# Convolution module, two squared-ReLU feed-forwards and two-kind attention over 256 tokens

A Trainium2 kernel in Tile, and a series of changes to it. Each change is traced through the code, then its result is given.

The kernel walks a list of 368 steps, each with one weight unit that SyncE loads into `raw` and that ScalarE with GpSimd or VectorE splits into `hi` and `lo` parts; loads and splits run a few steps ahead of the matmuls. Steps 0 to 31 are the gated convolution, 32 to 47 its output projection, 48 to 175 the first feed-forward, 176 to 239 the attention mixer, and 240 to 367 the second feed-forward. After each step `run_pending` lowers the counts of deferred functions and emits those that fall due, in list order. Matmul results live in two `ps2` slots of two PSUM banks and four `ps1` slots of one bank, and the residual stays in `res`. Tile derives waits from the order of the code, which is written under `with tc.manual_schedule():`.

## The inputs

The reference program's inputs, by name, type and shape:

~~~text
x: float32 [1, 256, 2048]
norm_mix_g: float32 [1, 2048]
norm_ffn_g: float32 [1, 2048]
final_norm_g: float32 [2048]
conv_w_pw1: float32 [1, 2048, 4096]
conv_b_pw1: float32 [1, 4096]
conv_w_dw: float32 [1, 31, 2048]
conv_b_dw: float32 [1, 2048]
conv_ln_g: float32 [1, 2048]
conv_ln_b: float32 [1, 2048]
conv_w_pw2: float32 [1, 2048, 2048]
conv_b_pw2: float32 [1, 2048]
na_w_qkv: float32 [0, 2048, 6144]
na_b_qkv: float32 [0, 6144]
na_rpb: float32 [0, 16, 15, 31]
na_w_o: float32 [0, 2048, 2048]
na_b_o: float32 [0, 2048]
ffn_w_up: float32 [1, 2048, 8192]
ffn_w_down: float32 [1, 8192, 2048]
g_attn_2: float32 [1, 2048]
w_in_2: float32 [1, 2048, 6152]
b_f_2: float32 [1, 8]
g_out_sb_2: float32 [1, 1024]
g_out_fox_2: float32 [1, 1024]
w_out_2: float32 [1, 2048, 2048]
g_mlp_2: float32 [1, 2048]
w_up_2: float32 [1, 2048, 8192]
w_down_2: float32 [1, 8192, 2048]
g_final_2: float32 [2048]
~~~

## The kernel

This version passes the check below.

~~~python
from contextlib import ExitStack
import concourse.bass as bass
import concourse.tile as tile
from concourse import mybir
from concourse._compat import with_exitstack
from concourse.masks import make_identity
F32 = mybir.dt.float32
F32R = mybir.dt.float32r
AF = mybir.ActivationFunctionType
ALU = mybir.AluOpType
AX = mybir.AxisListType
PSUM = bass.MemoryType.PSUM
P = 128
T = 256
D = 2048
FF = 8192
KT = 31
PAD = 15
NB = 16
HD = 128
EPS1 = 1e-5
EPS2 = 1e-6
NEG = -3.0e38
N_PE = 4
N_PE_LAST = (10, 15)
LOADS = 3
SPLITS = 2
@with_exitstack
def kernel_body(
    ctx, tc, x, norm_mix_g, norm_ffn_g, final_norm_g, w_pw1, b_pw1, w_dw, b_dw,
    ln_g, ln_b, w_pw2, b_pw2, ffn_up, ffn_down, g_attn, w_in, b_f, g_out_sb,
    g_out_fox, w_out, g_mlp, w_up2, w_down2, g_final, out,
):
    nc = tc.nc
    x, out = x[0], out[0]
    norm_mix_g, norm_ffn_g, g_attn, g_mlp = (a[0] for a in (norm_mix_g, norm_ffn_g, g_attn, g_mlp))
    w_pw1, b_pw1, w_dw, b_dw, ln_g, ln_b, w_pw2, b_pw2 = (
        a[0] for a in (w_pw1, b_pw1, w_dw, b_dw, ln_g, ln_b, w_pw2, b_pw2))
    ffn_up, ffn_down, w_in, w_out, w_up2, w_down2 = (
        a[0] for a in (ffn_up, ffn_down, w_in, w_out, w_up2, w_down2))
    g_out_sb, g_out_fox = g_out_sb[0], g_out_fox[0]
    const = ctx.enter_context(tc.tile_pool(name="const", bufs=1))
    wpool = ctx.enter_context(tc.tile_pool(name="wpool", bufs=3))
    xpool = ctx.enter_context(tc.tile_pool(name="xpool", bufs=7))
    work = ctx.enter_context(tc.tile_pool(name="work", bufs=6))
    small = ctx.enter_context(tc.tile_pool(name="small", bufs=2))
    psum = ctx.enter_context(tc.tile_pool(name="psum", bufs=2, space=PSUM))
    def ps2(shape, name):
        return psum.tile(shape, F32, tag="ps2", name=name, bufs=2)
    def ps1(shape, name):
        return psum.tile(shape, F32, tag="ps1", name=name, bufs=4)
    def wk(shape, name):
        return work.tile(shape, F32, tag="wk", name=name)
    def xt_tile(name):
        return xpool.tile([P, 4, 2, T], F32R, tag="xt", name=name)
    state = {}
    ident = const.tile([P, P], F32, name="ident")
    ones = const.tile([P, P], F32, name="ones")
    ones_c = const.tile([P, P], F32, name="ones_c")
    fmask = const.tile([P, 3, P], F32, name="fmask")
    smask = const.tile([P, 3, P], F32, name="smask")
    tri = const.tile([P, P], F32, name="tri")
    col = const.tile([P, 4], F32, name="col")
    vt = const.tile([P, 176], F32, name="vt")
    wd = const.tile([P, NB, 32], F32, name="wd")
    bf16c = const.tile([16, 1], F32, name="bf16c")
    gcomb = const.tile([P, NB], F32, name="gcomb")
    res = const.tile([P, 2, D], F32, name="res")
    one_c, eps1_c, eps2_c, zero_c = (col[:, i:i + 1] for i in range(4))
    G_MIX, G_FFN, G_ATTN, G_MLP, G_FIN, B_DW, LN_G, LN_B = (16 * i for i in range(8))
    B_PW1, G_SB, G_FOX = 128, 160, 168
    def vcol(base, i):
        return vt[:, base + i:base + i + 1]
    def bcast_rows(v, name):
        t = xpool.tile([P, D], F32, tag="xt", name=name)
        nc.scalar.dma_start(out=t, in_=bass.AP(tensor=v.tensor, offset=v.offset, ap=[[0, P], [1, D]]))
        return t
    steps = []
    def unit_std(w, r0, c0):
        return ([(4, 512, 0, w[r0:r0 + 512, c0:c0 + 512])], "v")
    raws, parts = {}, {}
    def load(i):
        srcs, lo = steps[i][0]
        raw = wpool.tile([P, D], F32, tag="raw", name=f"raw{i}")
        for k, width, off, ap in srcs:
            dst = raw.rearrange("p (k c) -> p k c", k=k)
            n = ap.shape[1]
            nc.sync.dma_start(out=dst[:, :, off:off + n], in_=ap.rearrange("(k p) c -> p k c", p=P))
        raws[i] = raw
    def split(i):
        srcs, eng = steps[i][0]
        raw = raws.pop(i)
        hi = wpool.tile([P, D], F32R, tag="hi", name=f"hi{i}")
        lo = wpool.tile([P, D], F32R, tag="lo", name=f"lo{i}")
        nc.scalar.copy(hi, raw)
        e = nc.gpsimd if eng == "p" else nc.vector
        e.tensor_tensor(out=lo, in0=raw, in1=hi.bitcast(F32), op=ALU.subtract)
        k = srcs[0][0]
        parts[i] = (hi.rearrange("p (k c) -> p k c", k=k), lo.rearrange("p (k c) -> p k c", k=k))
    pending = []
    def defer(n, fn):
        pending.append([n, fn])
    def step(unit, fn):
        steps.append((unit, fn))
    def run_pending():
        for e in pending:
            e[0] -= 1
        while True:
            for j, e in enumerate(pending):
                if e[0] <= 0:
                    pending.pop(j)
                    e[1]()
                    break
            else:
                return
    def emit_all():
        nl = ns = 0
        for i, (unit, fn) in enumerate(steps):
            while nl < min(len(steps), i + LOADS + SPLITS):
                load(nl)
                nl += 1
                if ns < nl - LOADS:
                    split(ns)
                    ns += 1
            while ns < min(len(steps), i + SPLITS + 1):
                split(ns)
                ns += 1
            hi, lo = parts.pop(i)
            fn(hi, lo)
            run_pending()
        while pending:
            run_pending()
    mm = nc.tensor.matmul
    def split_act(src, hi, lo):
        nc.scalar.copy(hi, src)
        nc.vector.tensor_tensor(out=lo, in0=src, in1=hi.bitcast(F32), op=ALU.subtract)
    def transpose_chunk(src, h, c, gain, dst):
        pt = ps1([P, 4, P], f"pt{h}{c}")
        for k in range(4):
            nc.tensor.transpose(pt[:, k, :], src[:, k * P:(k + 1) * P], ident)
        xf = wk([P, 4, P], "xf")
        g = gain[:, 4 * c:4 * c + 4].unsqueeze(2).to_broadcast([P, 4, P])
        nc.vector.tensor_tensor(out=xf, in0=pt, in1=g, op=ALU.mult)
        split_act(xf, dst[:, :, 0, h * P:(h + 1) * P], dst[:, :, 1, h * P:(h + 1) * P])
    def newton(r, a, t):
        nc.vector.tensor_tensor(out=t, in0=r, in1=r, op=ALU.mult)
        nc.vector.tensor_tensor(out=t, in0=t, in1=a, op=ALU.mult)
        nc.vector.tensor_scalar(out=t, in0=t, scalar1=-0.5, scalar2=1.5, op0=ALU.mult, op1=ALU.add)
        nc.vector.tensor_tensor(out=r, in0=r, in1=t, op=ALU.mult)
    def rstd_of(ss, eps, name):
        a = small.tile([P, 2], F32, tag="rs_a", name="rs_a")
        t = small.tile([P, 2], F32, tag="rs_t", name="rs_t")
        r = small.tile([P, 2], F32, tag=name, name=name)
        nc.vector.tensor_reduce(out=a, in_=ss, axis=AX.X, op=ALU.add)
        nc.vector.tensor_scalar(out=a, in0=a, scalar1=1.0 / D, scalar2=eps, op0=ALU.mult, op1=ALU.add)
        nc.scalar.activation(out=t, in_=a, func=AF.Ln)
        nc.scalar.activation(out=r, in_=t, func=AF.Exp, scale=-0.5)
        newton(r, a, t)
        return r
    def sumsq(ss, h, c):
        junk = wk([P, 512], "junk")
        nc.scalar.activation(out=junk, in_=res[:, h, c * 512:(c + 1) * 512], func=AF.Square,
                             accum_out=ss[:, h, c:c + 1])
    def new_ss(name):
        return small.tile([P, 2, 4], F32, tag="ss", name=name, bufs=2)
    def ws_unit(ps, hi, lo, xt, kq, m0=0, nm=4):
        for m in range(nm):
            for k in range(4):
                wh, wl = hi[:, k, m * P:(m + 1) * P], lo[:, k, m * P:(m + 1) * P]
                o = ps[m]
                last = kq == 3 and k == 3
                if last:
                    mm(o[:, 0:T], wl, xt[:, k, 0, :], start=False, stop=False, skip_group_check=True)
                mm(o, wh, xt[:, k, :, :], start=(kq == 0 and k == 0), stop=last)
                if not last:
                    mm(o[:, 0:T], wl, xt[:, k, 0, :], start=False, stop=False, skip_group_check=True)
    def xs_unit(ps, hi, lo, xt, first, last):
        for h in range(2):
            tok = slice(h * P, (h + 1) * P)
            for k in range(4):
                xh, xl = xt[:, k, 0, tok], xt[:, k, 1, tok]
                mm(ps[h], xh, hi[:, k, :], start=(first and k == 0), stop=False)
                mm(ps[h], xh, lo[:, k, :], start=False, stop=False)
                mm(ps[h], xl, hi[:, k, :], start=False, stop=(last and k == 3))
    s1 = ExitStack()
    p1 = s1.enter_context(tc.tile_pool(name="stage1", bufs=1))
    def prologue():
        for h in range(2):
            for j in range(2):
                nc.sync.dma_start(out=res[:, h, j * 1024:(j + 1) * 1024],
                                  in_=x[h * P:(h + 1) * P, j * 1024:(j + 1) * 1024])
        make_identity(nc, ident)
        nc.vector.memset(col[:, 0:1], 1.0)
        nc.vector.memset(col[:, 1:2], EPS1)
        nc.vector.memset(col[:, 2:3], EPS2)
        nc.vector.memset(col[:, 3:4], 0.0)
        nc.vector.memset(ones, 1.0)
        va = wk([P, P], "va")
        vb = wk([P, P], "vb")
        for i, g in enumerate((norm_mix_g, norm_ffn_g, g_attn, g_mlp, final_norm_g, b_dw, ln_g, ln_b)):
            nc.scalar.dma_start(out=va[16 * i:16 * i + 16, :], in_=g.rearrange("(k p) -> k p", p=P))
        nc.scalar.dma_start(out=vb[0:32, :], in_=b_pw1.rearrange("(k p) -> k p", p=P))
        nc.scalar.dma_start(out=vb[32:40, :], in_=g_out_sb.rearrange("(k p) -> k p", p=P))
        nc.scalar.dma_start(out=vb[40:48, :], in_=g_out_fox.rearrange("(k p) -> k p", p=P))
        wdr = wpool.tile([P, D], F32, tag="raw", name="wdr")[0:KT, :]
        nc.scalar.dma_start(out=wdr, in_=w_dw)
        rowbc = bcast_rows(b_pw2, "bpw2")
        for j in range(2):
            nc.scalar.dma_start(out=bf16c[8 * j:8 * j + 8, :], in_=b_f.rearrange("o p -> p o"))
        ss0 = new_ss("ss0")
        for h in range(2):
            for c in range(4):
                sumsq(ss0, h, c)
        r = rstd_of(ss0, EPS1, "r0")
        pv = ps1([P, 512], "pv")
        nc.tensor.transpose(pv[:, 0:P], va, ident)
        nc.tensor.transpose(pv[:, P:176], vb[:48, :], ident[:48, :48])
        nc.scalar.copy(vt, pv[:, :176])
        xts = []
        for c in range(4):
            xt = xt_tile(f"xa{c}")
            xts.append(xt)
            for h in range(2):
                xn = wk([P, 512], "xn")
                src = res[:, h, c * 512:(c + 1) * 512]
                if h == 0:
                    nc.scalar.activation(out=xn, in_=src, func=AF.Copy, scale=r[:, h:h + 1])
                else:
                    nc.vector.tensor_scalar(out=xn, in0=src, scalar1=r[:, h:h + 1], scalar2=None, op0=ALU.mult)
                transpose_chunk(xn, h, c, vt[:, G_MIX:G_MIX + 16], xt)
        state["xa"] = xts
        pw = ps1([P, NB, 32], "pw")
        for cb in range(NB):
            nc.tensor.transpose(pw[:, cb, 0:KT], wdr[:, cb * P:(cb + 1) * P], ident[:KT, :KT])
        nc.vector.tensor_copy(wd[:, :, 0:KT], pw[:, :, 0:KT])
        for h in range(2):
            nc.gpsimd.tensor_tensor(out=res[:, h, :], in0=res[:, h, :], in1=rowbc, op=ALU.add)
        nc.gpsimd.memset(ones_c, 1.0 / 1024)
        nc.gpsimd.memset(fmask, 0.0)
        nc.gpsimd.memset(smask, 1.0)
        nc.gpsimd.memset(tri, -1.0)
        for b in (0, 2):
            nc.gpsimd.affine_select(out=fmask[:, b, :], in_=fmask[:, b, :], pattern=[[-1, P]],
                                    compare_op=ALU.is_ge, fill=NEG, base=0, channel_multiplier=1)
            nc.gpsimd.affine_select(out=smask[:, b, :], in_=smask[:, b, :], pattern=[[1, P]],
                                    compare_op=ALU.is_ge, fill=0.0, base=-1, channel_multiplier=-1)
        nc.gpsimd.affine_select(out=tri, in_=tri, pattern=[[-1, P]], compare_op=ALU.is_ge,
                                fill=0.0, base=0, channel_multiplier=1)
    xs_t = p1.tile([P, NB, T], F32, name="xs_t")
    u_t = [p1.tile([P, 2, T + 2 * PAD], F32, name=f"u{i}") for i in range(3)]
    acc0 = p1.tile([P, T], F32, name="acc0")
    acc1 = p1.tile([P, T], F32, name="acc1")
    acc2 = p1.tile([P, T], F32, name="acc2")
    s_bc = p1.tile([P, T], F32, name="s_bc")
    delta = p1.tile([P, T], F32, name="delta")
    lnr = p1.tile([P, T], F32, name="lnr")
    groups = [(2 * i, 2 * i + 1) for i in range(7)] + [(14,), (15,)]
    def glu(gi, ps):
        cbs = groups[gi]
        u = u_t[gi % 3]
        for i, cb in enumerate(cbs):
            sg = wk([P, T], "sg")
            nc.scalar.activation(out=sg, in_=ps[:, 2 + i, :], func=AF.Sigmoid, bias=vcol(B_PW1, 16 + cb))
            nc.vector.scalar_tensor_tensor(out=u[:, i, PAD:PAD + T], in0=ps[:, i, :], scalar=vcol(B_PW1, cb),
                                           in1=sg, op0=ALU.add, op1=ALU.mult)
    def diags(gi):
        cbs = groups[gi]
        n = N_PE if len(cbs) == 2 else N_PE_LAST[gi - 7]
        dg = []
        for i, cb in enumerate(cbs):
            for j in range(n):
                if len(dg) % 8 == 0:
                    t = p1.tile([P, 8, P], F32, tag="dg", name=f"dg{gi}", bufs=3)
                d = t[:, len(dg) % 8, :]
                nc.scalar.activation(out=d, in_=ident, func=AF.Copy, scale=wd[:, cb, j:j + 1])
                dg.append(d)
        return dg
    def stats(xs, last=False):
        sq = wk([P, T], "sq")
        nc.scalar.activation(out=sq, in_=xs, func=AF.Square)
        if not last:
            nc.gpsimd.tensor_tensor(out=acc1, in0=acc1, in1=xs, op=ALU.add)
            nc.gpsimd.tensor_tensor(out=acc2, in0=acc2, in1=sq, op=ALU.add)
        return sq
    def conv(gi):
        cbs = groups[gi]
        u = u_t[gi % 3]
        dg = state.pop(("dg", gi))
        ca = ps1([P, 2, T], f"ca{gi}")
        if len(cbs) == 2:
            n = N_PE
            for i in range(2):
                for j in range(n):
                    mm(ca[:, i, :], dg[i * n + j], u[:, i, j:j + T], start=(j == 0), stop=(j == n - 1))
            for j in range(n, KT):
                for i, cb in enumerate(cbs):
                    nc.vector.scalar_tensor_tensor(out=ca[:, i, :], in0=u[:, i, j:j + T],
                                                   scalar=wd[:, cb, j:j + 1], in1=ca[:, i, :],
                                                   op0=ALU.mult, op1=ALU.add)
            for i, cb in enumerate(cbs):
                v = xs_t[:, cb, :]
                if cb < 8:
                    nc.scalar.activation(out=v, in_=ca[:, i, :], func=AF.Identity, bias=vcol(B_DW, cb))
                    nc.gpsimd.tensor_tensor(out=acc0, in0=acc0, in1=v, op=ALU.add)
                else:
                    nc.vector.scalar_tensor_tensor(out=v, in0=ca[:, i, :], scalar=vcol(B_DW, cb), in1=s_bc,
                                                   op0=ALU.add, op1=ALU.subtract)
                    stats(v)
            if gi == 3:
                sp = ps1([P, T], "sp")
                mm(sp, ones_c, acc0, start=True, stop=True)
                nc.scalar.copy(s_bc, sp)
                nc.gpsimd.memset(ones_c, 1.0 / D)
                for cb in range(8):
                    nc.gpsimd.tensor_tensor(out=xs_t[:, cb, :], in0=xs_t[:, cb, :], in1=s_bc, op=ALU.subtract)
                    stats(xs_t[:, cb, :])
        else:
            cb = cbs[0]
            n = N_PE_LAST[gi - 7]
            for j in range(n):
                mm(ca[:, 0, :], dg[j], u[:, 0, j:j + T], start=(j == 0), stop=(j == n - 1))
            a = [wk([P, T], f"cv{i}") for i in range(2)]
            for j in range(n, KT):
                i = (j - n) % 2
                w = wd[:, cb, j:j + 1]
                src = u[:, 0, j:j + T]
                if j == n:
                    nc.vector.tensor_scalar(out=a[0], in0=src, scalar1=w, scalar2=vcol(B_DW, cb),
                                            op0=ALU.mult, op1=ALU.add)
                else:
                    nc.vector.scalar_tensor_tensor(out=a[i], in0=src, scalar=w, in1=s_bc if j == n + 1 else a[i],
                                                   op0=ALU.mult, op1=ALU.subtract if j == n + 1 else ALU.add)
            nc.vector.tensor_tensor(out=a[0], in0=a[0], in1=a[1], op=ALU.add)
            nc.vector.tensor_tensor(out=xs_t[:, cb, :], in0=ca[:, 0, :], in1=a[0], op=ALU.add)
            state["sq", cb] = stats(xs_t[:, cb, :], last=True)
    def layer_norm():
        e = ps1([P, 2, T], "lne")
        for i, rows in enumerate(((acc1, xs_t[:, 14, :], xs_t[:, 15, :]),
                                  (acc2, state.pop(("sq", 14)), state.pop(("sq", 15))))):
            for j, rr in enumerate(rows):
                mm(e[:, i, :], ones_c, rr, start=(j == 0), stop=(j == 2))
        nc.scalar.copy(delta, e[:, 0, :])
        a, t = wk([P, T], "ln_a"), wk([P, T], "ln_t")
        nc.vector.tensor_tensor(out=t, in0=delta, in1=delta, op=ALU.mult)
        nc.vector.scalar_tensor_tensor(out=a, in0=e[:, 1, :], scalar=EPS1, in1=t, op0=ALU.add, op1=ALU.subtract)
        nc.scalar.activation(out=t, in_=a, func=AF.Ln)
        nc.scalar.activation(out=lnr, in_=t, func=AF.Exp, scale=-0.5)
        newton(lnr, a, t)
        ys = [xt_tile(f"y{q}") for q in range(4)]
        for cb in range(NB):
            t = wk([P, T], "ln_x")
            nc.vector.tensor_tensor(out=t, in0=xs_t[:, cb, :], in1=delta, op=ALU.subtract)
            nc.vector.tensor_tensor(out=t, in0=t, in1=lnr, op=ALU.mult)
            y = wk([P, T], "ln_y")
            nc.scalar.activation(out=y, in_=t, func=AF.Silu, bias=vcol(LN_B, cb), scale=vcol(LN_G, cb))
            split_act(y, ys[cb // 4][:, cb % 4, 0, :], ys[cb // 4][:, cb % 4, 1, :])
        state["y"] = ys
    def stage1_group(gi):
        cbs = groups[gi]
        if len(cbs) == 2:
            for kq in range(4):
                c0 = cbs[0] * P
                unit = ([(4, 512, 0, w_pw1[kq * 512:(kq + 1) * 512, c0:c0 + 256]),
                         (4, 512, 256, w_pw1[kq * 512:(kq + 1) * 512, D + c0:D + c0 + 256])], "p")
                def fn(hi, lo, kq=kq):
                    if kq == 0:
                        state["pw1"] = ps2([P, 4, T], f"pw1_{gi}")
                        state["dg", gi] = diags(gi)
                    ps, xt = state["pw1"], state["xa"][kq]
                    for m in range(4):
                        for k in range(4):
                            wh, wl = hi[:, k, m * P:(m + 1) * P], lo[:, k, m * P:(m + 1) * P]
                            first = kq == 0 and k == 0
                            last = kq == 3 and k == 3
                            mm(ps[:, m, :], wh, xt[:, k, 0, :], start=first and m % 2 == 0, stop=False,
                               skip_group_check=True)
                            mm(ps[:, m, :], wh, xt[:, k, 1, :], start=False, stop=False, skip_group_check=True)
                            mm(ps[:, m, :], wl, xt[:, k, 0, :], start=False, stop=last, skip_group_check=True)
                    if kq == 3:
                        glu(gi, ps)
                        defer(2, lambda: conv(gi))
                step(unit, fn)
        else:
            for kq in range(2):
                c0 = cbs[0] * P
                unit = ([(8, 256, 0, w_pw1[kq * 1024:(kq + 1) * 1024, c0:c0 + P]),
                         (8, 256, P, w_pw1[kq * 1024:(kq + 1) * 1024, D + c0:D + c0 + P])], "p")
                def fn(hi, lo, kq=kq):
                    if kq == 0:
                        state["pw1"] = ps2([P, 4, T], f"pw1_{gi}")
                        state["dg", gi] = diags(gi)
                    ps = state["pw1"]
                    for m in range(2):
                        for k in range(8):
                            xt = state["xa"][(kq * 8 + k) // 4]
                            wh, wl = hi[:, k, m * P:(m + 1) * P], lo[:, k, m * P:(m + 1) * P]
                            o = ps[:, 2 * m, :]
                            mm(o, wh, xt[:, k % 4, 0, :], start=(kq == 0 and k == 0), stop=False)
                            mm(o, wh, xt[:, k % 4, 1, :], start=False, stop=False)
                            mm(o, wl, xt[:, k % 4, 0, :], start=False, stop=(kq == 1 and k == 7))
                    if kq == 1:
                        glu(gi, ps)
                        if gi == 7:
                            defer(1, lambda: conv(gi))
                        else:
                            conv(gi)
                            layer_norm()
                step(unit, fn)
    def post_chunk(c, ss, gain, xts, delay):
        for h in range(2):
            sumsq(ss, h, c)
        def tr():
            xt = xt_tile("xn")
            for h in range(2):
                transpose_chunk(res[:, h, c * 512:(c + 1) * 512], h, c, gain, xt)
            xts.append(xt)
            if len(xts) == 4 and "after" in state:
                state.pop("after")()
        defer(delay, tr)
    def pw2():
        def evac(ps, c):
            for h in range(2):
                r = res[:, h, c * 512:(c + 1) * 512]
                nc.vector.tensor_tensor(out=r, in0=ps[h], in1=r, op=ALU.add)
            if c == 0:
                state["ss"] = new_ss("ss1")
                state["xt"] = []
            post_chunk(c, state["ss"], vt[:, G_FFN:G_FFN + 16], state["xt"], 1)
            if c == 3:
                r = rstd_of(state["ss"], EPS1, "r1")
                r2 = small.tile([P, 2], F32, tag="rsq", name="rsq1")
                nc.vector.tensor_tensor(out=r2, in0=r, in1=r, op=ALU.mult)
                state["rsq"] = r2
                s1.close()
        order = [(q, c) for q in range(4) for c in (0, 1)] + [(q, c) for c in (2, 3) for q in range(4)]
        for q, c in order:
            def fn(hi, lo, q=q, c=c):
                if q == 0:
                    if c < 2:
                        state["pp", c] = [ps1([P, 512], f"pp{c}{h}") for h in range(2)]
                    else:
                        t = ps2([P, 2, 512], f"pp{c}")
                        state["pp", c] = [t[:, h, :] for h in range(2)]
                ps = state["pp", c]
                xs_unit(ps, hi, lo, state["y"][q], q == 0, q == 3)
                if q == 3:
                    evac(ps, c)
            step(unit_std(w_pw2, q * 512, c * 512), fn)
    def ffn(w_u, w_d, tail):
        NG = FF // 512
        def up(g):
            for kq in range(4):
                def fn(hi, lo, kq=kq):
                    if kq == 0:
                        state["up"] = [ps2([P, 2, 512], f"up{i}") for i in range(2)]
                    pss = state["up"]
                    ws_unit([pss[m // 2][:, m % 2, :] for m in range(4)], hi, lo, state["xt"][kq], kq)
                    if kq == 3:
                        act = xt_tile("act")
                        for i in range(2):
                            ps = pss[i]
                            t = wk([P, 2, T], "u_t")
                            nc.scalar.copy(t, ps[:, :, T:2 * T])
                            z = wk([P, 2, T], "u_z")
                            nc.vector.tensor_tensor(out=z, in0=ps[:, :, 0:T], in1=t, op=ALU.add)
                            nc.vector.scalar_tensor_tensor(out=z, in0=z, scalar=0.0, in1=z, op0=ALU.max, op1=ALU.mult)
                            split_act(z, act[:, 2 * i:2 * i + 2, 0, :], act[:, 2 * i:2 * i + 2, 1, :])
                        state["act", g] = act
                step(unit_std(w_u, kq * 512, g * 512), fn)
        def down(g):
            for c in range(4):
                def fn(hi, lo, c=c):
                    ps = [ps1([P, 512], f"dn{h}") for h in range(2)]
                    xs_unit(ps, hi, lo, state["act", g], True, True)
                    for h in range(2):
                        r = res[:, h, c * 512:(c + 1) * 512]
                        nc.vector.scalar_tensor_tensor(out=r, in0=ps[h], scalar=state["rsq"][:, h:h + 1], in1=r,
                                                       op0=ALU.mult, op1=ALU.add)
                    if g == NG - 1:
                        tail(c)
                    if c == 3:
                        state.pop(("act", g))
                step(unit_std(w_d, g * 512, c * 512), fn)
        up(0)
        for g in range(NG):
            if g + 1 < NG:
                up(g + 1)
            down(g)
    def ffn1_tail(c):
        if c == 0:
            state["ss"] = new_ss("ss2")
            state["xt"] = []
            nc.vector.tensor_tensor(out=gcomb, in0=vt[:, G_FIN:G_FIN + 16], in1=vt[:, G_ATTN:G_ATTN + 16], op=ALU.mult)
            state["row"] = bcast_rows(final_norm_g, "gfin1")
        post_chunk(c, state["ss"], gcomb, state["xt"], 1)
        if c == 3:
            state["r1"] = rstd_of(state["ss"], EPS1, "r1")
            state["after"] = second_norm
    def second_norm():
        r1, rowbc = state["r1"], state.pop("row")
        ss = new_ss("ss3")
        for c in range(4):
            for h in range(2):
                r = res[:, h, c * 512:(c + 1) * 512]
                nc.vector.scalar_tensor_tensor(out=r, in0=r, scalar=r1[:, h:h + 1], in1=rowbc[:, c * 512:(c + 1) * 512],
                                               op0=ALU.mult, op1=ALU.mult)
                sumsq(ss, h, c)
        r2 = rstd_of(ss, EPS2, "r2")
        rt = small.tile([P, 2], F32, tag="rt", name="rt")
        nc.vector.tensor_tensor(out=rt, in0=r1, in1=r2, op=ALU.mult)
        state["rt"] = rt
        pr = ps1([P, T], "pr")
        for h in range(2):
            dgr = wk([P, P], "dgr")
            nc.vector.tensor_scalar(out=dgr, in0=ident, scalar1=rt[:, h:h + 1], scalar2=None, op0=ALU.mult)
            mm(pr[:, h * P:(h + 1) * P], ones, dgr, start=True, stop=True)
        rb = state["ap"].tile([P, 2, T], F32, name="rb")
        nc.scalar.copy(rb[:, 0, :], pr)
        nc.scalar.activation(out=rb[:, 1, :], in_=pr, func=AF.Copy, scale=float(HD) ** -0.5)
        state["rb"] = rb
    s2 = ExitStack()
    def open_attention():
        ap = s2.enter_context(tc.tile_pool(name="attn", bufs=1))
        state["ap"] = ap
        wf = ap.tile([P, NB, 8], F32, name="wf")
        nc.scalar.dma_start(out=wf, in_=w_in[:, 6144:6152].rearrange("(k p) c -> p k c", p=P))
        state["wf"] = wf
    def forget_gate():
        ap, wf = state["ap"], state["wf"]
        pf = ps1([P, T], "pf")
        for kb in range(NB):
            rep = ap.tile([P, 16, 8], F32, tag="wfr", name="wfr", bufs=2)
            nc.vector.tensor_copy(rep, wf[:, kb, :].unsqueeze(1).to_broadcast([P, 16, 8]))
            wh = ap.tile([P, P], F32R, tag="wfh", name="wfh", bufs=2)
            wl = ap.tile([P, P], F32R, tag="wfl", name="wfl", bufs=2)
            split_act(rep.rearrange("p a b -> p (a b)"), wh, wl)
            xt = state["xt"][kb // 4]
            k = kb % 4
            mm(pf, wh, xt[:, k, 0, :], start=(kb == 0), stop=False)
            mm(pf, wh, xt[:, k, 1, :], start=False, stop=False)
            mm(pf, wl, xt[:, k, 0, :], start=False, stop=(kb == NB - 1))
        f = wk([16, T], "f_a")
        a = wk([16, T], "f_b")
        c16 = ap.tile([16, T], F32, name="c16")
        nc.vector.tensor_tensor(out=f, in0=pf[0:16, :], in1=state["rb"][0:16, 0, :], op=ALU.mult)
        nc.vector.tensor_scalar(out=f, in0=f, scalar1=bf16c, scalar2=None, op0=ALU.add)
        nc.scalar.activation(out=a, in_=f, func=AF.Abs)
        nc.scalar.activation(out=a, in_=a, func=AF.Exp, scale=-1.0)
        nc.scalar.activation(out=a, in_=a, func=AF.Ln, bias=one_c[0:16, :])
        nc.vector.scalar_tensor_tensor(out=f, in0=f, scalar=0.0, in1=a, op0=ALU.min, op1=ALU.subtract)
        nc.vector.memset(a, 1.0)
        nc.vector.tensor_tensor_scan(out=c16, data0=a, data1=f, initial=0.0, op0=ALU.mult, op1=ALU.add)
        state["c16"] = c16
    def attention(kind, grp, qk, v, mt):
        ap = state["ap"]
        qT, kT = qk
        out_steps = []
        for pair in range(2):
            st = {}
            heads = (2 * pair, 2 * pair + 1)
            def z_step(heads=heads, st=st):
                for h in heads:
                    z = ps1([P, 3, P], f"z{h}")
                    if kind == "fox":
                        hh = 4 * grp + h
                        lr = [wk([16, T], t) for t in ("lf", "rf")]
                        nc.vector.tensor_scalar(out=lr[0], in0=state["c16"], scalar1=ident[0:16, hh:hh + 1],
                                                scalar2=ident[0:16, 8 + hh:9 + hh], op0=ALU.mult, op1=ALU.subtract)
                        nc.vector.tensor_scalar(out=lr[1], in0=state["c16"], scalar1=ident[0:16, 8 + hh:9 + hh],
                                                scalar2=ident[0:16, hh:hh + 1], op0=ALU.mult, op1=ALU.add)
                        mm(z[:, 0, :], qT[:, h, 0:P], kT[:, h, 0:P], start=True, stop=False)
                        mm(z[:, 0, :], lr[0][:, 0:P], lr[1][:, 0:P], start=False, stop=True)
                        o = z[:, 1:3, :]
                        mm(o, qT[:, h, P:T], kT[:, h, :], start=True, stop=False)
                        mm(o, lr[0][:, P:T], lr[1], start=False, stop=True)
                        zm = ap.tile([P, 3, P], F32, tag="at", name="zm", bufs=6)
                        nc.vector.tensor_tensor(out=zm, in0=z, in1=fmask, op=ALU.add)
                        mx = small.tile([P, 2], F32, tag="mx", name="mx")
                        nc.vector.tensor_reduce(out=mx[:, 0:1], in_=zm[:, 0, :], axis=AX.X, op=ALU.max)
                        nc.vector.tensor_reduce(out=mx[:, 1:2], in_=zm[:, 1:3, :], axis=AX.XY, op=ALU.max)
                        nc.vector.tensor_scalar(out=mx, in0=mx, scalar1=-1.0, scalar2=None, op0=ALU.mult)
                        sm = small.tile([P, 2], F32, tag="sm", name="sm")
                        pe = ap.tile([P, 3, P], F32, tag="at", name="pe", bufs=6)
                        nc.scalar.activation(out=pe[:, 0, :], in_=zm[:, 0, :], func=AF.Exp, bias=mx[:, 0:1],
                                             accum_out=sm[:, 0:1])
                        nc.scalar.activation(out=pe[:, 1:3, :], in_=zm[:, 1:3, :], func=AF.Exp, bias=mx[:, 1:2],
                                             accum_out=sm[:, 1:2])
                        nc.vector.reciprocal(out=sm, in_=sm)
                        nc.vector.tensor_scalar(out=pe[:, 0, :], in0=pe[:, 0, :], scalar1=sm[:, 0:1], scalar2=None,
                                                op0=ALU.mult)
                        nc.vector.tensor_scalar(out=pe[:, 1:3, :], in0=pe[:, 1:3, :], scalar1=sm[:, 1:2], scalar2=None,
                                                op0=ALU.mult)
                        st["p", h] = pe
                    else:
                        mm(z[:, 0:2, :], kT[:, h, 0:P], qT[:, h, :], start=True, stop=True, skip_group_check=True)
                        mm(z[:, 2, :], kT[:, h, P:T], qT[:, h, P:T], start=False, stop=True, skip_group_check=True)
                        e = ap.tile([P, 3, P], F32, tag="at", name="e", bufs=6)
                        nc.scalar.activation(out=e, in_=z, func=AF.Abs)
                        nc.scalar.activation(out=e, in_=e, func=AF.Exp, scale=-1.0)
                        nc.scalar.activation(out=e, in_=e, func=AF.Ln, bias=one_c)
                        nc.vector.scalar_tensor_tensor(out=e, in0=z, scalar=0.0, in1=e, op0=ALU.max, op1=ALU.add)
                        nc.vector.tensor_tensor(out=e, in0=e, in1=smask, op=ALU.mult)
                        st["e", h] = e
                        st["z", h] = z
            def mid_step(heads=heads, st=st):
                for h in heads:
                    if kind == "fox":
                        pe = st["p", h]
                        pt = ps1([P, 3, P], "pT")
                        for b in range(3):
                            nc.tensor.transpose(pt[:, b, :], pe[:, b, :], ident)
                        a = ap.tile([P, 3, P], F32, tag="at", name="pTs", bufs=6)
                        nc.scalar.copy(a, pt)
                    else:
                        z, e = st["z", h], st["e", h]
                        mm(z[:, 0:2, :], tri, e[:, 0:2, :], start=False, stop=True, skip_group_check=True)
                        mm(z[:, 2, :], tri, e[:, 2, :], start=False, stop=True, skip_group_check=True)
                        mm(z[:, 1, :], state["negones"], e[:, 2, :], start=False, stop=True, skip_group_check=True)
                        a = ap.tile([P, 3, P], F32, tag="at", name="a", bufs=6)
                        nc.scalar.activation(out=a, in_=z, func=AF.Exp)
                        nc.vector.tensor_tensor(out=a, in0=a, in1=smask, op=ALU.mult)
                    st["a", h] = a
            def av_step(heads=heads, st=st):
                o = ps1([P, 2, T], "o")
                for i, h in enumerate(heads):
                    a = st["a", h]
                    if kind == "fox":
                        b01, b2 = a[:, 0:2, :], a[:, 2, :]
                    else:
                        b01, b2 = a[:, 0:2, :], a[:, 2, :]
                    mm(o[:, i, :], v[:, 0, h * HD:(h + 1) * HD], b01, start=(i == 0), stop=True, skip_group_check=True)
                    mm(o[:, i, P:T], v[:, 1, h * HD:(h + 1) * HD], b2, start=False, stop=True, skip_group_check=True)
                sq = wk([P, 2, T], "osq")
                nc.scalar.activation(out=sq, in_=o, func=AF.Square)
                st["o"], st["sq"] = o, sq
            def norm_step(heads=heads, st=st):
                o, sq = st["o"], st["sq"]
                m = ps1([P, 2, T], "om")
                mm(m, state["ones_h"], sq, start=True, stop=True)
                l, r, t = wk([P, 2, T], "hl"), wk([P, 2, T], "hr"), wk([P, 2, T], "ht")
                nc.scalar.activation(out=l, in_=m, func=AF.Ln, bias=eps2_c)
                nc.scalar.activation(out=r, in_=l, func=AF.Exp, scale=-0.5)
                nc.vector.tensor_tensor(out=t, in0=r, in1=r, op=ALU.mult)
                nc.vector.scalar_tensor_tensor(out=t, in0=m, scalar=EPS2, in1=t, op0=ALU.add, op1=ALU.mult)
                nc.vector.tensor_scalar(out=t, in0=t, scalar1=-0.5, scalar2=1.5, op0=ALU.mult, op1=ALU.add)
                nc.vector.tensor_tensor(out=r, in0=r, in1=t, op=ALU.mult)
                for i, h in enumerate(heads):
                    g = vcol(G_FOX if kind == "fox" else G_SB, 4 * grp + h)
                    nc.vector.scalar_tensor_tensor(out=l[:, i, :], in0=o[:, i, :], scalar=g, in1=r[:, i, :],
                                                   op0=ALU.mult, op1=ALU.mult)
                split_act(l, mt[:, heads[0]:heads[0] + 2, 0, :], mt[:, heads[0]:heads[0] + 2, 1, :])
            out_steps += [z_step, mid_step, av_step, norm_step]
        return out_steps
    GROUPS = (("fox", 0), ("fox", 1), ("sb", 0), ("sb", 1))
    def mixer():
        def proj(kind, grp, gi):
            base = 0 if kind == "sb" else 3072
            for which in (0, 1):
                for kq in range(4):
                    def fn(hi, lo, kq=kq, which=which):
                        ap = state["ap"]
                        if kq == 0:
                            state["pj"] = [ps2([P, 2, 512], f"pj{i}") for i in range(2)]
                        pss = state["pj"]
                        ws_unit([pss[m // 2][:, m % 2, :] for m in range(4)], hi, lo, state["xt"][kq], kq)
                        if kq == 3:
                            dst = ap.tile([P, 4, T], F32, tag="qk", name=f"qk{which}", bufs=4)
                            rb = state["rb"][:, 1 - which:2 - which, :].to_broadcast([P, 2, T])
                            for i in range(2):
                                t = wk([P, 2, T], "q_t")
                                nc.scalar.copy(t, pss[i][:, :, T:2 * T])
                                nc.vector.tensor_tensor(out=t, in0=pss[i][:, :, 0:T], in1=t, op=ALU.add)
                                nc.vector.tensor_tensor(out=dst[:, 2 * i:2 * i + 2, :], in0=t, in1=rb, op=ALU.mult)
                            state["qk", gi, which] = dst
                            if gi == 0 and which == 0:
                                defer(1, forget_gate)
                    step(unit_std(w_in, kq * 512, base + 1024 * which + 512 * grp), fn)
            for kq in range(4):
                def fn(hi, lo, kq=kq):
                    ap = state["ap"]
                    if kq == 0:
                        state["pjv"] = [ps1([P, 512], f"pv{h}") for h in range(2)]
                    xs_unit(state["pjv"], hi, lo, state["xt"][kq], kq == 0, kq == 3)
                    if kq == 3:
                        v = ap.tile([P, 2, 512], F32, tag="v", name="v", bufs=2)
                        for h in range(2):
                            nc.scalar.activation(out=v[:, h, :], in_=state["pjv"][h], func=AF.Copy,
                                                 scale=state["rt"][:, h:h + 1])
                        mt = xt_tile("mt")
                        state["mt", gi] = mt
                        sts = attention(kind, grp, (state["qk", gi, 0], state["qk", gi, 1]), v, mt)
                        for n, s in zip((1, 2, 3, 4, 5, 6, 7, 8), sts):
                            defer(n, s)
                step(unit_std(w_in, kq * 512, base + 2048 + 512 * grp), fn)
        for gi, (kind, grp) in enumerate(GROUPS):
            proj(kind, grp, gi)
        rows = {0: 1024, 1: 1536, 2: 0, 3: 512}
        for c in range(4):
            for gi in range(3):
                def fn(hi, lo, gi=gi, c=c):
                    if gi == 0:
                        state["wo"] = [ps1([P, 512], f"wo{h}") for h in range(2)]
                    xs_unit(state["wo"], hi, lo, state["mt", gi], gi == 0, gi == 2)
                    if gi == 2:
                        for h in range(2):
                            r = res[:, h, c * 512:(c + 1) * 512]
                            nc.vector.tensor_tensor(out=r, in0=state["wo"][h], in1=r, op=ALU.add)
                step(unit_std(w_out, rows[gi], c * 512), fn)
        for c in range(4):
            def fn(hi, lo, c=c):
                ps = [ps1([P, 512], f"wo{h}") for h in range(2)]
                xs_unit(ps, hi, lo, state["mt", 3], True, True)
                for h in range(2):
                    r = res[:, h, c * 512:(c + 1) * 512]
                    nc.vector.tensor_tensor(out=r, in0=ps[h], in1=r, op=ALU.add)
                if c == 0:
                    state["ss"] = new_ss("ss4")
                    state["xt"] = []
                post_chunk(c, state["ss"], vt[:, G_MLP:G_MLP + 16], state["xt"], 1)
                if c == 3:
                    r = rstd_of(state["ss"], EPS2, "r1")
                    r2 = small.tile([P, 2], F32, tag="rsq", name="rsq2")
                    nc.vector.tensor_tensor(out=r2, in0=r, in1=r, op=ALU.mult)
                    state["rsq"] = r2
            step(unit_std(w_out, rows[3], c * 512), fn)
    def ffn2_tail(c):
        if c == 0:
            state["ss"] = new_ss("ss5")
            state["row"] = bcast_rows(g_final, "gfin2")
        rowbc = state["row"]
        for h in range(2):
            sumsq(state["ss"], h, c)
        for h in range(2):
            r = res[:, h, c * 512:(c + 1) * 512]
            nc.vector.tensor_tensor(out=r, in0=r, in1=rowbc[:, c * 512:(c + 1) * 512], op=ALU.mult)
        if c == 3:
            r = rstd_of(state["ss"], EPS2, "r1")
            for cc in range(2):
                for h in range(2):
                    v = res[:, h, cc * 1024:(cc + 1) * 1024]
                    if h == 0:
                        nc.scalar.activation(out=v, in_=v, func=AF.Copy, scale=r[:, h:h + 1])
                    else:
                        nc.vector.tensor_scalar(out=v, in0=v, scalar1=r[:, h:h + 1], scalar2=None, op0=ALU.mult)
                    eng = nc.sync if h == 0 else nc.scalar
                    eng.dma_start(out=out[h * P:(h + 1) * P, cc * 1024:(cc + 1) * 1024], in_=v)
    for gi in range(len(groups)):
        stage1_group(gi)
    pw2()
    ffn(ffn_up, ffn_down, ffn1_tail)
    mixer()
    ffn(w_up2, w_down2, ffn2_tail)
    first_ffn = steps[48][1]
    def opened(hi, lo):
        open_attention()
        ones_h = state["ap"].tile([P, P], F32, name="ones_h")
        nc.gpsimd.memset(ones_h, 1.0 / HD)
        negones = state["ap"].tile([P, P], F32, name="negones")
        nc.gpsimd.memset(negones, -1.0)
        state["ones_h"], state["negones"] = ones_h, negones
        first_ffn(hi, lo)
    steps[48] = (steps[48][0], opened)
    with tc.manual_schedule():
        nc.gpsimd.memset(acc0, 0.0)
        nc.gpsimd.memset(acc1, 0.0)
        nc.gpsimd.memset(acc2, 0.0)
        for u in u_t:
            nc.gpsimd.memset(u, 0.0)
        prologue()
        emit_all()
    s2.close()
_INS = ["x", "norm_mix_g", "norm_ffn_g", "final_norm_g", "conv_w_pw1", "conv_b_pw1", "conv_w_dw",
        "conv_b_dw", "conv_ln_g", "conv_ln_b", "conv_w_pw2", "conv_b_pw2", "ffn_w_up", "ffn_w_down",
        "g_attn_2", "w_in_2", "b_f_2", "g_out_sb_2", "g_out_fox_2", "w_out_2", "g_mlp_2", "w_up_2",
        "w_down_2", "g_final_2"]
_OUTS = [((1, 256, 2048), "float32")]
def kernel(**inputs):
    import numpy as _np
    import concourse.bacc as _bacc
    import concourse.tile as _tile
    from concourse import mybir as _mybir
    from concourse.bass_utils import run_bass_kernel_spmd as _run
    nc = _bacc.Bacc("TRN2", target_bir_lowering=False, num_devices=1)
    arrays, args = {}, []
    for name in _INS:
        a = _np.ascontiguousarray(inputs[name])
        arrays[f"in_{name}_dram"] = a
        args.append(nc.dram_tensor(f"in_{name}_dram", a.shape, _mybir.dt.from_np(a.dtype), kind="ExternalInput").ap())
    for i, (shape, dtype) in enumerate(_OUTS):
        dt = _mybir.dt.from_np(_np.dtype(dtype))
        args.append(nc.dram_tensor(f"out_{i}_dram", shape, dt, kind="ExternalOutput").ap())
    with _tile.TileContext(nc) as tc:
        kernel_body(tc, *args)
    r = _run(nc, [arrays], core_ids=[0])
    got = tuple(r.results[0][f"out_{i}_dram"] for i in range(len(_OUTS)))
    return got[0]
~~~

## The check

Each version is built for the chip and then run in the instruction-level simulator with its race detector on. The run must end, and the outputs must be finite and agree with the reference within bounds. A version can fail by a data race (a PSUM bank conflict among them), a semaphore race, a deadlock, NaN or inf, wrong values, a read of memory that it has not written, or a refusal by the build. The simulator fills memory that was never written with NaN and refuses most reads of bytes that still belong to an earlier tile. Tile gives a tile its slot at its first write; tiles of one tag take their slots in the order in which the code first writes them, while other ready work may be reordered; a deadlock over slots is found when the kernel is built.

## Change 1, to the kernel above

~~~diff
--- before.py
+++ after.py
@@ -505,19 +505,23 @@
                 nc.vector.scalar_tensor_tensor(out=r, in0=r, scalar=r1[:, h:h + 1], in1=rowbc[:, c * 512:(c + 1) * 512],
                                                op0=ALU.mult, op1=ALU.mult)
                 sumsq(ss, h, c)
-        r2 = rstd_of(ss, EPS2, "r2")
-        rt = small.tile([P, 2], F32, tag="rt", name="rt")
-        nc.vector.tensor_tensor(out=rt, in0=r1, in1=r2, op=ALU.mult)
-        state["rt"] = rt
-        pr = ps1([P, T], "pr")
-        for h in range(2):
-            dgr = wk([P, P], "dgr")
-            nc.vector.tensor_scalar(out=dgr, in0=ident, scalar1=rt[:, h:h + 1], scalar2=None, op0=ALU.mult)
-            mm(pr[:, h * P:(h + 1) * P], ones, dgr, start=True, stop=True)
-        rb = state["ap"].tile([P, 2, T], F32, name="rb")
-        nc.scalar.copy(rb[:, 0, :], pr)
-        nc.scalar.activation(out=rb[:, 1, :], in_=pr, func=AF.Copy, scale=float(HD) ** -0.5)
-        state["rb"] = rb
+        def rate():
+            r2 = rstd_of(ss, EPS2, "r2")
+            rt = small.tile([P, 2], F32, tag="rt", name="rt")
+            nc.vector.tensor_tensor(out=rt, in0=r1, in1=r2, op=ALU.mult)
+            state["rt"] = rt
+            def spread():
+                pr = ps1([P, T], "pr")
+                for h in range(2):
+                    dgr = wk([P, P], "dgr")
+                    nc.vector.tensor_scalar(out=dgr, in0=ident, scalar1=rt[:, h:h + 1], scalar2=None, op0=ALU.mult)
+                    mm(pr[:, h * P:(h + 1) * P], ones, dgr, start=True, stop=True)
+                rb = state["ap"].tile([P, 2, T], F32, name="rb")
+                nc.scalar.copy(rb[:, 0, :], pr)
+                nc.scalar.activation(out=rb[:, 1, :], in_=pr, func=AF.Copy, scale=float(HD) ** -0.5)
+                state["rb"] = rb
+            defer(1, spread)
+        defer(1, rate)
     s2 = ExitStack()
     def open_attention():
         ap = s2.enter_context(tc.tile_pool(name="attn", bufs=1))
@@ -554,7 +558,7 @@
     def attention(kind, grp, qk, v, mt):
         ap = state["ap"]
         qT, kT = qk
-        out_steps = []
+        per_pair = []
         for pair in range(2):
             st = {}
             heads = (2 * pair, 2 * pair + 1)
@@ -649,8 +653,8 @@
                     nc.vector.scalar_tensor_tensor(out=l[:, i, :], in0=o[:, i, :], scalar=g, in1=r[:, i, :],
                                                    op0=ALU.mult, op1=ALU.mult)
                 split_act(l, mt[:, heads[0]:heads[0] + 2, 0, :], mt[:, heads[0]:heads[0] + 2, 1, :])
-            out_steps += [z_step, mid_step, av_step, norm_step]
-        return out_steps
+            per_pair.append((z_step, mid_step, av_step, norm_step))
+        return [s for both in zip(*per_pair) for s in both]
     GROUPS = (("fox", 0), ("fox", 1), ("sb", 0), ("sb", 1))
     def mixer():
         def proj(kind, grp, gi):
~~~

The change defers the end of `second_norm` through `rate` and `spread`, and makes `attention` alternate the steps of its two head pairs. Two things are to be checked: whether `state["rb"]` and `state["rt"]` are set before the projections read them, and whether the four `ps1` slots suffice for the `z` tiles of both pairs beside the `wo` tiles of the last group.

`second_norm` is called from `tr` at the end of step 175. The entries made there put `rate` at the end of step 176 and `spread` at the end of step 177. The first reader of `state["rb"]` is step 179, where `kq == 3` of the first projection, and `state["rt"]` is first read in step 187. Both are set in time.

The last group's `v` projection ends with step 223. In the alternated list, `z_step` of heads 0 and 1 follows step 223, that of heads 2 and 3 follows step 224, and `mid_step` of heads 0 and 1 follows step 225. For "sb" each `z` lives until the `Exp` in `mid_step`. Step 224 writes two `wo` tiles, read only in step 226. Two plus two fill `ps1`.

Head 2's first matmul now waits for a slot. The matmuls that would finish `z` of heads 0 and 1, and the rest of `wo`, stand behind it, and the Trainium skill's TensorE page states that matmuls start in program order. On ScalarE, a strict FIFO, the next `nc.scalar.copy(hi, raw)` stands behind head 2's `AF.Abs`, so three `raw` tiles stay held and the following load waits. Nothing can move.

Verdict: it deadlocks.

Result: the version deadlocked.

~~~text
DeadlockException: Deadlock detected!
Tile z2_11036 (needed by I-11037, InstMatmult from kernel.py::599) is waiting for a slot of tag 'ps1' of pool 'psum' (bufs=4); all of that tag's slots are held by wo0_11010, wo1_11011, z0_10986, z1_10995.
Tile raw230_11096 (needed by I-11097, InstDMACopy from kernel.py::88) is waiting for a slot of tag 'raw' of pool 'wpool' (bufs=3); all of that tag's slots are held by raw227_10952, raw228_11004, raw229_11054.
If the tiles on a line above must be live at the same time, raise bufs= for their tag or give some of them another tag.
  line 796, in kernel: with _tile.TileContext(nc) as tc:
~~~

## Change 2, to the kernel above

~~~diff
--- before.py
+++ after.py
@@ -21,7 +21,7 @@
 EPS1 = 1e-5
 EPS2 = 1e-6
 NEG = -3.0e38
-N_PE = 4
+N_PE = 3
 N_PE_LAST = (10, 15)
 LOADS = 3
 SPLITS = 2
~~~

The change lowers `N_PE` from 4 to 3, so that in paired groups one tap per channel block moves from the matmuls to the vector loop. Two things are to be checked: whether `diags` and `conv` agree on the count and index of the `dg` entries, and whether the matmuls and the vector loop together add each of the `KT` taps into `ca` exactly once.

`diags` takes `n = N_PE` for a pair and appends three entries for each of the two blocks, six in all. `if len(dg) % 8 == 0` holds only at length 0, so one `dg` tile carries them in places 0 to 5; places 6 and 7 are neither written nor read. `conv` takes the same `n` and indexes `dg[i * n + j]`, which gives 0 to 2 for the first block and 3 to 5 for the second, the order in which they were appended. Pairs still use one tile each and the single groups two, so the three `dg` slots cover step 28, where group 6 holds one and group 7 two.

The matmuls cover j = 0, 1, 2, with `start=(j == 0)` and `stop=(j == n - 1)` on j = 2. The second block's start clears the bank's written-bits after the first block's last matmul, and leaves its data in place. The vector loop `for j in range(n, KT)` covers 3 to 30, 28 taps.

Three and 28 make 31, the value of `KT`, with none twice. Each vector step has one PSUM input, `ca`, and the highest column of `u` read is 285 of 286.

Verdict: it passes the check.

Result: the version passed the check.

## Change 3, to the kernel above

~~~diff
--- before.py
+++ after.py
@@ -297,6 +297,13 @@
                     nc.vector.scalar_tensor_tensor(out=ca[:, i, :], in0=u[:, i, j:j + T],
                                                    scalar=wd[:, cb, j:j + 1], in1=ca[:, i, :],
                                                    op0=ALU.mult, op1=ALU.add)
+            defer(4 if gi < 6 else 1, lambda: conv_out(gi, ca))
+        else:
+            state["dgl", gi] = dg
+            conv_last(gi, ca)
+    def conv_out(gi, ca):
+        cbs = groups[gi]
+        if True:
             for i, cb in enumerate(cbs):
                 v = xs_t[:, cb, :]
                 if cb < 8:
@@ -314,7 +321,9 @@
                 for cb in range(8):
                     nc.gpsimd.tensor_tensor(out=xs_t[:, cb, :], in0=xs_t[:, cb, :], in1=s_bc, op=ALU.subtract)
                     stats(xs_t[:, cb, :])
-        else:
+    def conv_last(gi, ca):
+        cbs, u, dg = groups[gi], u_t[gi % 3], state.pop(("dgl", gi))
+        if True:
             cb = cbs[0]
             n = N_PE_LAST[gi - 7]
             for j in range(n):
~~~

The change splits `conv` into `conv`, `conv_out` and `conv_last`, deferring `conv_out` by four steps for paired groups before the last pair and by one for that pair. Two things are to be checked: whether each `conv_out` runs before `layer_norm` and after the `conv_out` that writes `s_bc`, where it needs it, and whether the longer life of `ca` fits the four `ps1` slots.

`conv(gi)` of a pair is emitted at the end of step 4gi+4. For gi = 0 to 5 the count 4 puts `conv_out` at the ends of steps 8, 12, 16, 20, 24 and 28. For gi = 6, `conv` comes at the end of step 28 and `conv_out`, with count 1, at the end of step 29. `layer_norm()` is called in step 31, after all seven, so blocks 0 to 13 of `xs_t` and their sums come earlier in the code; `conv_last` writes blocks 14 and 15 at the end of step 29 and in step 31. `s_bc` is written by `conv_out(3)` at step 20, and its readers outside that call follow at steps 24, 28, 29 and 31.

For gi up to 5, both `conv_out(gi)` and `conv(gi+1)` fall due at the end of step 4gi+8; for gi = 6 both fall due at the end of step 29. `run_pending` takes the first due entry of the list, and `conv_out(gi)` was appended earlier, so the old `ca` gets its last readers before the new `ca` is written. The `pw1` tiles are of tag `ps2`. In `ps1` one `ca` waits, `sp` joins it once, and a following `ca` makes three of four slots. The reads of `u` and `dg` stay in `conv` or in `conv_last`, which it calls.

Verdict: it passes the check.

Result: the version passed the check.
